# A change to a kernel

A Trainium2 kernel in raw Bass. Each change is traced through the code before it is run; then its result is given, and at the end why.

## The inputs

From the reference program:

~~~python
D_MODEL = 1024
BATCH = 1
SEQ = 512
DEPTH = 2
EPS = 1e-6
RWKV_HEADS = 8
RWKV_HEAD_DIM = 64
RWKV_DIM = RWKV_HEADS * RWKV_HEAD_DIM
DECAY_LORA = 64
AAA_LORA = 64
GATE_LORA = 160
RWKV_IN = 3 * RWKV_DIM + DECAY_LORA + AAA_LORA + GATE_LORA
GN_EPS = 64e-5
MLA_HEADS = 4
MLA_NOPE = 64
MLA_ROPE = 32
MLA_QK = MLA_NOPE + MLA_ROPE
MLA_V = 64
MLA_DIM = MLA_HEADS * MLA_V
Q_LORA = 192
KV_LORA = 128
MLA_IN = Q_LORA + KV_LORA + MLA_ROPE
ROPE_THETA = 10000.0
Q_BLOCK = 128
GMLP_GROUPS = 4
GMLP_GROUP_DIM = 64
GMLP_DIM = GMLP_GROUPS * GMLP_GROUP_DIM
CHUNK = 128
GMLP_IN = 2 * GMLP_DIM
N_IN = RWKV_IN + MLA_IN + GMLP_IN
D_MIX = RWKV_DIM + MLA_DIM + GMLP_DIM
MEM_TOKENS = 256
MEM_HEADS = 4
MEM_HEAD_DIM = 64
MEM_DIM = MEM_HEADS * MEM_HEAD_DIM
N_GROUPS = 4
EXPERTS_PER_GROUP = 8
N_EXPERTS = N_GROUPS * EXPERTS_PER_GROUP
TOP_K = 2
D_EXPERT = 512
MOE_BLOCK = 128
kernel_name = 'hybrid_rwkv7_mla_gmlp_memxattn_hmoe'
~~~

The reference program's inputs, by name, type and shape:

~~~text
x: float32 [1, 512, 1024]
mem: float32 [1, 256, 1024]
positions: int32 [1, 512]
norm_mix_g: float32 [2, 1024]
w_in: float32 [2, 1024, 2688]
shift_mu: float32 [2, 1824]
rwkv_w0: float32 [2, 512]
rwkv_w_up: float32 [2, 64, 512]
rwkv_a0: float32 [2, 512]
rwkv_a_up: float32 [2, 64, 512]
rwkv_g_up: float32 [2, 160, 512]
rwkv_k_k: float32 [2, 512]
rwkv_k_a: float32 [2, 512]
rwkv_r_k: float32 [2, 8, 64]
rwkv_ln_g: float32 [2, 512]
rwkv_ln_b: float32 [2, 512]
mla_q_norm_g: float32 [2, 192]
mla_w_uq: float32 [2, 192, 384]
mla_kv_norm_g: float32 [2, 128]
mla_w_ukv: float32 [2, 128, 512]
mla_q_g: float32 [2, 96]
mla_k_g: float32 [2, 96]
gmlp_v_norm_g: float32 [2, 256]
gmlp_ws: float32 [2, 4, 128, 128]
gmlp_b: float32 [2, 4, 128]
w_out: float32 [2, 1024, 1024]
mem_norm_g: float32 [1024]
mem_w_kv: float32 [1024, 512]
mem_k_g: float32 [64]
norm_mem_g: float32 [2, 1024]
mem_w_q: float32 [2, 1024, 256]
mem_q_g: float32 [2, 64]
mem_w_o: float32 [2, 256, 1024]
norm_ffn_g: float32 [2, 1024]
moe_w_group: float32 [2, 1024, 4]
moe_b_group: float32 [2, 4]
moe_w_expert: float32 [2, 1024, 32]
moe_b_expert: float32 [2, 32]
moe_w1: float32 [2, 32, 1024, 512]
moe_w3: float32 [2, 32, 1024, 512]
moe_w2: float32 [2, 32, 512, 1024]
~~~

## The kernel

This version passes the check below. Parts that the changes do not touch are left out, as marked.

~~~python
import numpy as np
import concourse.bass as bass
from concourse import mybir
from contextlib import ExitStack
F32 = mybir.dt.float32
I32 = mybir.dt.int32
ALU = mybir.AluOpType
ACT = mybir.ActivationFunctionType
AX = mybir.AxisListType.X
P = 128
DEPTH, SEQ, D = 2, 512, 1024
NT = SEQ // P
KD = D // P
MEM = 256
RC = 4
RH, RN = 8, 64
HEADS = 4
QK, NOPE, HALF = 96, 64, 16
NG, NE, EPG = 4, 32, 8
DE = 512
HM = DE // P
CAP = 64
# ... lines 23 to 44 left out
        self.sem, self.n = sem, 0
# ... lines 46 to 51 left out
def build(nc, xT_d, memT_d, pos_d, inv_d, colp_d, memcol_d, w_in_d, lora_d, gup_d, gup2_d, wuq_d, wukv_d, wsT_d,
          gb_d, w_out_d, wkv_d, wm_d, wr_d, br_d, we_d, out_d):
    ctx = ExitStack()
    with ctx:
        ys_d = nc.dram_tensor("expert_rows", (NE * CAP, D), F32, kind="Internal").ap()
        def sb(name, shape, dt=F32):
            return ctx.enter_context(nc.sbuf_tensor(name, shape, dt))
        stage = []
        held = [ExitStack()]
        def sem(name):
            stage.append(held[0].enter_context(nc.semaphore(name)))
            return stage[-1]
# ... lines 64 to 76 left out
        s_yg1 = [ctx.enter_context(nc.semaphore(f"first_rows_gathered{i}")) for i in range(NT)]
        s_yg2 = [ctx.enter_context(nc.semaphore(f"second_rows_gathered{i}")) for i in range(NT)]
# ... lines 79 to 84 left out
        B = [ctx.enter_context(nc.psum_tensor(f"bank{i}", [P, 512], F32)) for i in range(8)]
        xT = sb("xT", [P, KD, SEQ])
        hT = sb("hT", [P, KD, SEQ])
        ring = sb("ring", [P, 6, 4096])
        arena = sb("arena", [P, 10880])
        ident = sb("ident", [P, P])
        ones_mean = sb("ones_mean", [P, P])
        ones = sb("ones", [P, P])
        head_sum = sb("head_sum", [P, P])
        head_mean = sb("head_mean", [P, P])
        before = sb("before", [P, P])
# ... lines 96 to 104 left out
        epsc = sb("epsc", [P, 3])
# ... lines 106 to 114 left out
        memKT = sb("memKT", [P, 2, MEM])
# ... lines 116 to 136 left out
        def col(name, i=0):
            return colp[:, COLS[name] + i:COLS[name] + i + 1]
        def keep_busy(bank, n, w):
            for _ in range(n):
                nc.tensor.matmul(bank[:, 0:w], ident[:, :], mask4[:, 0:w // P, :], start=True, stop=True)
        s_par = layer_sem("params_loaded")
        s_sq, s_sqd = layer_sem("squares"), layer_sem("squares_summed")
        s_rt, s_h = layer_sem("norm_root"), layer_sem("h_ready")
        s_rr, s_rb = layer_sem("norm_factors"), layer_sem("norm_factors_spread")
# ... lines 146 to 152 left out
        rs4 = small[:, 624:628]
        def norm_squares(eng, n0, sqb, grown=None):
            for k in range(KD):
# ... lines 156 to 159 left out
                eng.activation(sqb[:, k % 2, :], xT[:, k, :], ACT.Square).then_inc(s_sq, 1)
            eng.activation(small[:, 628:629], epsc[:, 0:1], ACT.Sqrt)
# ... lines 162 to 168 left out
        def norm_mean(eng, n0, acc):
            eng.wait_ge(s_sqd, n0 * KD)
            for i in range(NT):
                last = nc.tensor.matmul(B[7][:, i:i + 1], acc[:, i * P:(i + 1) * P], ones_mean[:, 0:1],
                                        start=True, stop=True)
            last.then_inc(s_nm, 1)
        def norm_root(eng, n0):
# ... lines 176 to 190 stand in the diff
        def head_sums(bank, j, src, weight):
            return nc.tensor.matmul(bank[:, 2 * j:2 * j + 2], src, weight.rearrange("p (e n) -> p e n", e=2)
                                    [:, :, 0], start=True, stop=True)
        head_give = ring[:, 5, 1536:2048].rearrange("p (c n) -> p c n", c=RC)
        def heads_summed(bank, src):
            for c in range(RC):
                for i in range(NT):
                    last = nc.tensor.matmul(bank[32 * i:32 * i + 32, 0:P], head_pick[:, c, :],
                                            src[:, c, i * P:(i + 1) * P], start=c == 0, stop=c == RC - 1)
            return last
        def heads_given(bank, c, src):
            return nc.tensor.matmul(bank[:, :], head_give[:, c, :], src, start=True, stop=True)
        def root_by_tile(eng, out, src):
            for i in range(NT):
                rows = slice(32 * i, 32 * i + 32)
                last = eng.activation(out[rows, i * P:(i + 1) * P], src[rows, :], ACT.Sqrt)
            return last
        def head_spread(out, src):
            for e in range(2):
                last = nc.tensor.matmul(out[RN * e:RN * (e + 1), :], src[:, e:e + 1].to_broadcast([P, RN]),
# ... lines 211 to 216 stand in the diff
        def load_w_in(eng, lay, units):
            for c in units:
                c0, w = UNIT_AT[c], UNIT_W[c]
                eng.dma_start(ins_flat[c], w_in_d[lay, :, KD * c0:KD * (c0 + w)].rearrange("a p n -> p (a n)")
                              ).then_inc(s_win[c], 16)
        def load_columns(eng, lay):
            eng.dma_start(colp[:, :], colp_d[lay].rearrange("a p n -> p (a n)")).then_inc(s_col, 16)
        def token_squares(eng, i, done, means):
            if i >= 2:
                eng.wait_ge(means, i - 1)
            eng.activation(sqx[i % 2], xT[:, :, i * P:(i + 1) * P], ACT.Square).then_inc(done, 1)
# ... lines 228 to 239 stand in the diff
                    eng.indirect_dma_start(out=yg[k][i], out_offset=None, in_=ys_d,
                                           in_offset=bass.IndirectOffsetOnAxis(ap=slots_i[k][:, i:i + 1],
                                                                               axis=0)).then_inc((s_yg1, s_yg2)[k][i], 16)
        def combine_scale(eng, i, done):
            eng.wait_ge(s_yg1[i], 16 * done)
            eng.activation(yg[0][i], yg[0][i], ACT.Copy, scale=gate1[:, i:i + 1]).then_inc(s_cs, 1)
        def combine_pair(eng, i, done):
            eng.wait_ge(s_cs, i + 1)
            eng.wait_ge(s_yg2[i], 16 * done)
# ... lines 249 to 258 left out
        def combine_add(eng, i):
            eng.wait_ge(s_cf, i + 1)
            for half in range(2):
                x = xT[:, 4 * half:4 * half + 4, i * P:(i + 1) * P]
                eng.tensor_tensor(x, x, B[2 * i + half][:, :].rearrange("p (k t) -> p k t", k=4),
                                  ALU.add).then_inc(s_ca, 1)
        def combine_adds(eng, done):
            for i in range(NT):
# ... lines 267 to 272 stand in the diff
        s_vc = sem("dve_order")
        s_ac = sem("act_order")
        s_gp = sem("pool_order")
        s_done = sem("setup_done")
        s_msq = sem("mem_squares")
        s_mms = sem("mem_mean")
        s_mrt = sem("mem_root")
        s_mh = sem("mem_normed")
        s_mkv = sem("mem_kv")
        s_mev = sem("mem_kv_copied")
        s_mk2 = sem("mem_k_mean")
        vch, ach, gch = Chain(s_vc), Chain(s_ac), Chain(s_gp)
        s_im, s_ix, s_ik = sem("memory_loaded"), sem("x_loaded"), sem("w_kv_loaded")
        s_xsq, s_xms = sem("x_squares"), sem("x_means")
        memx = arena[:, 0:2048].rearrange("p (k t) -> p k t", k=KD)
        memh = arena[:, 2048:4096].rearrange("p (k t) -> p k t", k=KD)
        wkv = arena[:, 4096:8192].rearrange("p (k n) -> p k n", k=KD)
        msq = ring_view(5, 2048, 512).rearrange("p (c t) -> p c t", c=2)
        ksq = ring_view(5, 2560, 512).rearrange("p (c t) -> p c t", c=2)
        krs = ring_view(5, 3072, 512).rearrange("p (c t) -> p c t", c=2)
        memcol = small[:, 600:609]
        with nc.Block() as block:
            @block.sync
            def _(eng):
# ... lines 297 to 299 left out
                eng.dma_start(memcol, memcol_d).then_inc(s_in, 16)
                eng.dma_start(xT[:, :, :], xT_d).then_inc(s_ix, 16)
                load_columns(eng, slice(0, 1))
                eng.dma_start(wkv, wkv_d).then_inc(s_ik, 16)
# ... lines 304 to 361 left out
            def _(eng):
# ... lines 363 to 384 left out
                eng.wait_ge(s_mrt, 1)
                rs = small[:, 256:512]
                v(eng.reciprocal(rs, rs))
                for k in range(KD):
# ... lines 389 to 400 stand in the diff
                eng.wait_ge(s_im, 16)
                eng.wait_ge(s_gc, 1)
                for k in range(KD):
                    if k >= 2:
                        eng.wait_ge(s_mms, k - 1)
                    eng.activation(msq[:, k % 2, :], memx[:, k, :], ACT.Square).then_inc(s_msq, 1)
                eng.wait_ge(s_mms, KD)
                eng.activation(small[:, 256:512], B[0][:, 0:MEM], ACT.Sqrt, bias=epsc[:, 0:1]).then_inc(s_mrt, 1)
# ... lines 409 to 427 stand in the diff
                for k in range(KD):
                    eng.wait_ge(s_msq, k + 1)
# ... lines 430 to 442 stand in the diff
                    for k in range(KD):
                        last = nc.tensor.matmul(B[2 + i][:, 0:MEM], memh[:, k, i * P:(i + 1) * P],
                                                wkv[:, k, MEM:2 * MEM], start=k == 0, stop=k == KD - 1)
                    last.then_inc(s_mkv, 1)
# ... lines 447 to 453 stand in the diff
        vch, ach, gch = Chain(s_vc), Chain(s_ac), Chain(s_gp)
        for layer in range(DEPTH):
            lay = slice(layer, layer + 1)
            for chain in (vch, ach, gch):
                chain.n = 0
            if layer:
# ... lines 460 to 465 stand in the diff
            shd = nrm_acc
            dest = {12: lora, 13: gd, 14: t14, 15: cq2, 16: ckv, 17: uT[:, 0, :], 18: uT[:, 1, :]}
# ... lines 468 to 496 left out
            with nc.Block() as block:
                @block.sync
# ... lines 499 to 506 stand in the diff
                    eng.dma_start(wuq[:, :, :], wuq_d[lay].rearrange("a p k n -> p (a k) n")).then_inc(s_par, 16)
                    eng.dma_start(wukv[:, :], wukv_d[lay].rearrange("a p n -> p (a n)")).then_inc(s_par, 16)
                    eng.dma_start(wr[:, :, :], wr_d[lay].rearrange("a p k n -> p (a k) n")).then_inc(s_par, 16)
                    eng.dma_start(brb[:, :], br_d[lay].broadcast_to([P, NG + NE])).then_inc(s_par, 16)
                    eng.wait_ge(s_par, 16 * NPAR)
                @block.gpsimd
                def _(eng):
                    g = gch.on(eng)
                    if layer:
# ... lines 516 to 526 left out
                def _(eng):
                    a = ach.on(eng)
                    def evict(n):
# ... lines 530 to 535 left out
                                eng.wait_ge(s_sh, m - 1)
                            eng.activation(shp[:, m % 2, 1:SEQ + 1], B[n % 4][:, :], ACT.Copy).then_inc(s_pad, 1)
                        else:
# ... lines 539 to 551 stand in the diff
                    eng.activation(half0[:, 0:8], colp[:, COLS["w0"]:COLS["w0"] + 8], ACT.Copy, scale=0.5)
                    eng.wait_ge(s_sh, 1)
                    a(eng.activation(lora[0:64, :], lora[0:64, :], ACT.Tanh))
# ... lines 555 to 557 left out
                    for c in range(RC):
                        eng.wait_ge(s_ap, c + 1)
                        eng.activation(X4[:, c, :], B[4 + c][:, :], ACT.Tanh, scale=0.5,
                                       bias=half0[:, 4 + c:5 + c]).then_inc(s_ta, 1)
                    evict(6)
                    for c in range(RC):
                        eng.wait_ge(s_wp, c + 1)
                        eng.activation(X3[:, c, :], B[4 + c][:, :], ACT.Tanh, scale=0.5,
                                       bias=half0[:, c:c + 1]).then_inc(s_th, 1)
# ... lines 567 to 569 left out
                    eng.activation(flat(kk_sq), flat(X1), ACT.Square).then_inc(s_b2, 1)
# ... lines 571 to 594 left out
                def _(eng):
                    v = vch.on(eng)
                    order = [(n, j) for n, j in enumerate(TILE_ORDER) if TILE[j][3]]
                    def shift(m):
# ... lines 599 to 602 left out
                        eng.scalar_tensor_tensor(out=dest[j], in0=shd[:, :], scalar=col("mu", j),
                                                 in1=shp[:, m % 2, 1:SEQ + 1], op0=ALU.mult,
                                                 op1=ALU.add).then_inc(s_sh, 1)
                        eng.wait_ge(s_sh, m + 1)
                    if layer:
# ... lines 608 to 614 stand in the diff
                    for m in range(7):
                        shift(m)
                    eng.wait_ge(s_th, 4)
# ... lines 618 to 623 left out
                    for c in range(RC):
                        eng.tensor_scalar(X1[:, c, :], kT[:, c, :], col("k_k", c), None, ALU.mult).then_inc(s_b1, 1)
# ... lines 626 to 638 left out
                    eng.reciprocal(hf, hf).then_inc(s_b3, 1)
# ... lines 640 to 656 left out
                    for c in range(RC):
                        last = eng.tensor_scalar(X6[:, c, :], X4[:, c, :], col("k_a", c), half0[:, 8 + c:9 + c],
# ... lines 659 to 661 left out
                    for c in range(RC):
                        eng.scalar_tensor_tensor(out=X4[:, c, :], in0=rT[:, c, :], scalar=col("r_k", c),
# ... lines 664 to 673 left out
                        eng.wait_ge(s_bs, 2 + c)
                        v(eng.tensor_tensor(bonus[:, c, :], B[4 + c][:, :], vT[:, c, :], ALU.mult))
# ... lines 676 to 681 stand in the diff
                            nc.tensor.matmul(B[4 + c][:, :], lora_w[64:128, c * P:(c + 1) * P], lora[64:128, :],
                                             start=True, stop=True).then_inc(s_ap, 1)
# ... lines 684 to 704 left out
                    if layer:
                        keep_busy(B[7], 10, 4 * P)
                        combine_flip(eng, 0)
                        for i in range(NT):
# ... lines 709 to 716 stand in the diff
                        eng.wait_ge(s_win[unit], 16 * layer + 16)
                        if n >= 4:
                            eng.wait_ge(s_pad, n - 3)
                        for k in range(KD):
                            if n == 0:
                                eng.wait_ge(s_h, k + 1)
                            last = nc.tensor.matmul(B[n % 4][0:w, :], ins_units[unit][:, k, u0:u0 + w], hT[:, k, :],
# ... lines 724 to 727 left out
                    eng.wait_ge(s_win[5], 16 * layer + 16)
                    for i in range(NT):
                        n = NTILE + i
                        eng.wait_ge(s_pad, n - 3)
                        for k in range(KD):
                            last = nc.tensor.matmul(B[n % 4][:, 0:288], hT[:, k, i * P:(i + 1) * P],
# ... lines 734 to 737 left out
            big = [ring[:, n, :].rearrange("p (h m t) -> p h m t", h=RH, m=4) for n in range(2)]
            XU = [ring_view(2, 1024 * n, 1024).rearrange("p (h t) -> p h t", h=RH) for n in range(2)]
# ... lines 740 to 742 left out
            Vt, Bt, Kt = [[h_flat[:, 512 * (3 * n + q):512 * (3 * n + q) + 512] for n in range(2)] for q in range(3)]
# ... lines 744 to 746 left out
            Um = ring_view(4, 512, 512).rearrange("p (h t) -> p h t", h=RH)
# ... lines 748 to 763 left out
            s_wbc = sem("tril_ak_v_copied")
# ... lines 765 to 771 left out
            s_w, s_wc, s_u, s_uc = sem("w_done"), sem("w_copied"), sem("u_done"), sem("u_copied")
            s_y, s_yc, s_st, s_stc = sem("y_done"), sem("y_copied"), sem("state_done"), sem("state_kept")
# ... lines 774 to 796 left out
            with nc.Block() as block:
                @block.tensor
                def _(eng):
                    def outputs(n):
                        s, tok = n % 2, slice(n * P, (n + 1) * P)
                        for c in range(RC):
# ... lines 803 to 806 left out
                            for m, Z in ((3, fours(Vt[s])), (2, fours(flat(Um)))):
                                for e in range(2):
                                    rows = slice(64 * e, 64 * e + 64)
# ... lines 810 to 813 left out
                    for n0 in (0, 2):
                        turned, levels = 16 * (n0 // 2), 22 * (n0 // 2)
                        if n0:
                            eng.wait_ge(s_wbc, 2)
                            eng.wait_ge(s_stc, 2)
                            eng.wait_ge(s_lr, 1)
                        for s in range(2):
                            n = n0 + s
                            tok = slice(n * P, (n + 1) * P)
                            for c in range(RC):
# ... lines 824 to 826 left out
                                for e in range(2):
                                    rows = slice(64 * e, 64 * e + 64)
                                    last = nc.tensor.matmul(B[6 * s + e][:, c * P:(c + 1) * P], AT[rows, c, tok],
                                                            BT[rows, c, tok], start=True, stop=True)
# ... lines 831 to 834 left out
                                for m, (lt, rt) in enumerate(((kT, AT), (BT, rT), (kT, rT))):
                                    for e in range(2):
                                        rows = slice(64 * e, 64 * e + 64)
                                        last = nc.tensor.matmul(B[2 + (g + e) % 4][:, m * P:(m + 1) * P],
                                                                lt[rows, c, tok], rt[rows, c, tok], start=True,
# ... lines 840 to 842 left out
                        for s in range(2):
                            n = n0 + s
                            tok = slice(n * P, (n + 1) * P)
                            for q, src in enumerate((vT, BT, kT)):
                                i = 3 * n + q
                                if i >= 2:
                                    eng.wait_ge(s_tc, i - 1)
                                for c in range(RC):
# ... lines 851 to 856 stand in the diff
                            for q in range(4):
                                if L:
# ... lines 859 to 876 left out
                        for s in range(2):
                            for h in range(RH):
# ... lines 879 to 901 left out
                        for s in range(2):
                            n = n0 + s
                            tok = slice(n * P, (n + 1) * P)
# ... lines 905 to 913 left out
                            if n < NT - 1:
                                for h in range(RH):
                                    rows = slice(64 * (h % 2), 64 * (h % 2) + 64)
                                    hs = slice(h * 64, (h + 1) * 64)
                                    last = nc.tensor.matmul(B[5][rows, (h // 2) * 64:(h // 2) * 64 + 64],
# ... lines 919 to 922 left out
                            else:
                                eng.wait_ge(s_wbc, 1)
                            for h in range(RH):
# ... lines 926 to 934 stand in the diff
                                                     stop=False)
                                    nc.tensor.matmul(B[0][:, 2 * i:2 * i + 1], sq15[0:96, t], lat_w[0:96, 1:2],
# ... lines 937 to 951 stand in the diff
                    eng.memset(lat_w[:, 2:3], 1.0 / P)
                    gch.on(eng)(eng.memset(lat_w[:, 0:2], 1.0 / 192))
# ... lines 954 to 957 left out
                    for n0 in (0, 2):
                        if n0:
                            eng.wait_ge(s_xa, 22)
                        for R in HALVES:
                            g(eng.tensor_copy(XLc[R, :, :].rearrange("p h (a two) -> p h a two", two=2)[:, :, :, 1],
                                              eye[R, :].rearrange("p (a two) -> p a two", two=2)[:, :, 1]
                                              .unsqueeze(1).to_broadcast([64, 2 * RH, 32])))
# ... lines 965 to 972 left out
                def _(eng):
                    for n0 in (0, 2):
# ... lines 975 to 985 left out
                        if n0 == 0:
                            eng.activation(sq14, t14, ACT.Square).then_inc(s_l1, 1)
                            eng.activation(sq15[0:96, :], cq2[0:96, :], ACT.Square).then_inc(s_l1, 1)
                            eng.activation(sqkv, ckv, ACT.Square).then_inc(s_l1, 1)
# ... lines 990 to 992 left out
                            eng.activation(gsq, gv.rearrange("p i (g n) -> p (i g) n", n=RN),
                                           ACT.Square).then_inc(s_gq, 1)
                        else:
                            eng.wait_ge(s_lr, 1)
                            eng.activation(lat, lat, ACT.Sqrt, bias=epsc[:, 0:1]).then_inc(s_l3, 1)
                            eng.wait_ge(s_gs, 1)
                            eng.activation(g_rs, g_rs, ACT.Sqrt, scale=1.0 / RN, bias=epsc[:, 0:1]).then_inc(s_l3, 1)
# ... lines 1000 to 1005 left out
                        for s in range(2):
                            eng.wait_ge(s_wb, n0 + s + 1)
                            eng.activation(flat(Wm[s]), B[s][:, :], ACT.Copy).then_inc(s_wbc, 1)
# ... lines 1009 to 1013 left out
                        for s in range(2):
                            n = n0 + s
                            eng.wait_ge(s_u, n + 1)
                            eng.activation(flat(Um), B[2][:, :], ACT.Copy).then_inc(s_uc, 1)
# ... lines 1018 to 1025 left out
                def _(eng):
                    v = vch.on(eng)
                    k = 0
                    for n0 in (0, 2):
# ... lines 1030 to 1074 left out
                        for s in range(2):
                            k += 1
                            eng.wait_ge(s_t1, k)
                            eng.tensor_copy(T1j[0:64, RH * s:RH * s + RH, :],
                                            B[2 + s][0:64, :].rearrange("p (h t) -> p h t", h=RH)).then_inc(s_tm, 1)
                        for s in range(2):
                            eng.wait_ge(s_u1, k - 1 + s)
                            eng.tensor_copy(XU[s][0:64, :, 64:128],
                                            B[6 + s][0:64, :].rearrange("p (h t) -> p h t", h=RH)).then_inc(s_xa, 1)
                        for s in range(2):
                            n = n0 + s
                            if n:
                                eng.wait_ge(s_w, n)
                                eng.wait_ge(s_wbc, n + 1)
# ... lines 1089 to 1098 left out
                            eng.wait_ge(s_st, n + 1)
                            v(eng.tensor_tensor(Stmp, bu, Stmp, ALU.add))
                            for e in range(2):
                                rows = slice(64 * e, 64 * e + 64)
# ... lines 1103 to 1134 left out
            with nc.Block() as block:
# ... lines 1136 to 1144 left out
                def _(eng):
                    eng.dma_start(wsm, wsT_d[lay].rearrange("a p g n -> p (a g) n")).then_inc(s_gw, 16)
                    for half in range(2):
                        for c in range(2):
                            eng.dma_start(gbb[64 * half:64 * half + 64, c, :],
                                          gb_d[lay, 2 * c + half, :].broadcast_to([64, P])).then_inc(s_gb, 16)
                @block.tensor
                def _(eng):
# ... lines 1153 to 1158 stand in the diff
                        nc.tensor.matmul(B[c][:, :], gup_w[:, c * P:(c + 1) * P], gd, start=True, stop=False)
# ... lines 1160 to 1165 stand in the diff
                    for c in range(1, RC):
                        gate(c)
                @block.scalar
                def _(eng):
                    for c in range(RC):
                        eng.wait_ge(s_gn2, c + 1)
                        eng.activation(X1[:, c, :], rT[:, c, :], ACT.Square).then_inc(s_gn3, 1)
                    eng.activation(small[:, 628:629], epsc[:, 0:1], ACT.Sqrt)
# ... lines 1174 to 1177 left out
                def _(eng):
# ... lines 1179 to 1182 left out
                    for c in range(RC):
                        if c == 0:
                            eng.wait_ge(s_gn4, 1)
                            v(eng.tensor_scalar(gn_var, B[4][:, 0:P], 1.0 / RN, GN_EPS, ALU.mult, ALU.add))
                            eng.reciprocal(gn_var, gn_var).then_inc(s_gn6, 1)
# ... lines 1188 to 1227 left out
            def mla_out(eng, h):
                rows = slice(64 * (h % 2), 64 * (h % 2) + 64)
                eng.wait_ge(s_pv, h + 1)
                eng.activation(hT[rows, 4 + h // 2, :], B[4 + h % 2][rows, :], ACT.Copy).then_inc(s_oc, 1)
# ... lines 1232 to 1245 left out
            def pv(eng, h):
                rows = slice(64 * (h % 2), 64 * (h % 2) + 64)
# ... lines 1248 to 1254 left out
            with nc.Block() as block:
                @block.sync
                def _(eng):
# ... lines 1258 to 1260 left out
                    eng.dma_start(ring[:, 5, :], wm_d[lay].rearrange("a p n -> p (a n)")).then_inc(s_wm, 16)
                @block.scalar
                def _(eng):
# ... lines 1264 to 1270 left out
                    eng.activation(qk_sq, q_sb.rearrange("p i h n -> p (i h) n"), ACT.Square).then_inc(s_r1, 1)
                    for i in range(NT):
# ... lines 1273 to 1278 left out
                        if i == 1:
                            eng.wait_ge(s_r2, 1)
                            eng.activation(qk_rs[:, 0:16], qk_rs[:, 0:16], ACT.Sqrt, scale=1.0 / QK,
                                           bias=epsc[:, 0:1]).then_inc(s_r3, 1)
                    eng.wait_ge(s_upc, 8)
                    eng.activation(k_sq, k_sb.rearrange("p i h n -> p (i h) n")[:, :, 0:NOPE],
                                   ACT.Square).then_inc(s_r1, 1)
                    eng.wait_ge(s_r2, 2)
                    eng.activation(qk_rs[:, 16:32], qk_rs[:, 16:32], ACT.Sqrt, scale=1.0 / QK,
                                   bias=epsc[:, 0:1]).then_inc(s_r3, 1)
                    for z in range(8):
                        eng.wait_ge(s_qt, z + 1)
                        dst = (qT if z < 4 else kTm)[0:QK, z % 4, :]
                        eng.activation(dst, B[z % 6][0:QK, :], ACT.Copy,
                                       scale=col("q_g" if z < 4 else "k_g")[0:QK, :]).then_inc(s_qc, 1)
                    n = 0
                    for h in range(HEADS):
                        for i in range(NT):
# ... lines 1297 to 1300 left out
                            eng.activation(Pm[n % 2][:, 0:w], B[n % 2][:, 0:w], ACT.Exp, scale=SC,
                                           bias=mx[:, n:n + 1], accum_out=sm[:, n:n + 1]).then_inc(s_ex2, 1)
# ... lines 1303 to 1449 left out
            def pv_x(eng, h):
                rows = slice(64 * (h % 2), 64 * (h % 2) + 64)
# ... lines 1452 to 1464 left out
            def out_x(eng, h):
                rows = slice(64 * (h % 2), 64 * (h % 2) + 64)
# ... lines 1467 to 1474 left out
            with nc.Block() as block:
# ... lines 1476 to 1480 left out
                def _(eng):
# ... lines 1482 to 1517 left out
                    for h in range(HEADS):
                        rows = slice(64 * (h % 2), 64 * (h % 2) + 64)
# ... lines 1520 to 1548 left out
                def _(eng):
# ... lines 1550 to 1556 left out
                    eng.activation(xf, B[2][:, 0:16], ACT.Sqrt, bias=epsc[:, 0:1]).then_inc(s_q3, 1)
# ... lines 1558 to 1576 left out
                def _(eng):
                    v = vch.on(eng)
                    def add_out(first):
                        for c in range(KD):
                            eng.wait_ge(s_o, first + c + 1)
                            eng.tensor_tensor(xT[:, c, :], xT[:, c, :], B[c % 4][:, :], ALU.add).then_inc(s_or, 1)
# ... lines 1583 to 1587 left out
                    for c in range(2):
                        if c == 0:
                            eng.wait_ge(s_q3, 1)
                            eng.reciprocal(xf, xf).then_inc(s_q5, 1)
# ... lines 1592 to 1643 left out
            s_xg, s_mu, s_hr, s_th = sem("tokens_ready"), sem("up_done"), sem("up_copied"), sem("up_flipped")
# ... lines 1645 to 1650 left out
            with nc.Block() as block:
# ... lines 1652 to 1656 left out
                def _(eng):
                    norm_spread(eng, 2)
                    keep_busy(B[6], 3, P)
                    for k in range(KD):
                        eng.wait_ge(s_h, 2 * KD + k + 1)
# ... lines 1662 to 1789 left out
            GROUPS = NE // GE
# ... lines 1791 to 1793 left out
            with nc.Block() as block:
                @block.sync
                def _(eng):
                    eng.sem_inc(s_yo[0], 32)
                    eng.sem_inc(s_yo[1], 32)
                    def turn(g, u, ups, downs, first=False, last=False):
                        z, x = u % 2, 1 - u % 2
                        if ups:
# ... lines 1802 to 1804 left out
                            eng.wait_ge(s_mu, GE * g + (u + 2))
                            load_unit(eng, x, 1, GE * g + (u + 3), s_e[3 * x + 1])
                        if downs:
                            eng.wait_ge(s_dn, GE * g + (u + 1))
                            load_unit(eng, z, 2, GE * g + (u + 2), s_e[3 * z + 2])
# ... lines 1810 to 1817 stand in the diff
                    load_unit(eng, 0, 0, 2, s_e[0])
                    eng.wait_ge(s_ua, 2)
                    load_unit(eng, 1, 0, 3, s_e[3])
                    eng.wait_ge(s_mu, 1)
# ... lines 1822 to 1829 left out
                    for z in range(2):
                        eng.wait_ge(s_yo[z], 32 * (NE // 2 + 1))
# ... lines 1832 to 1887 left out
                def _(eng):
                    def up_out(g, u):
                        w = u % 2
                        eng.wait_ge(s_mu, GE * g + (u + 1))
# ... lines 1892 to 1971 left out
            with nc.If(n_more > 0):
                with nc.Fori(0, n_more) as j:
                    e = nc.values_load(smalli[0:1, bass.ds(16 + j, 1)], min_val=0, max_val=NE - 1)
                    b = nc.values_load(smalli[0:1, bass.ds(32 + j, 1)], min_val=1, max_val=SEQ // CAP - 1)
                    with nc.Block() as block:
# ... lines 1977 to 1982 left out
                        def _(eng):
# ... lines 1984 to 1998 left out
                            for k in range(KD):
                                rows = slice(CAP * (k // 4), CAP * (k // 4) + CAP)
# ... lines 2001 to 2043 left out
        with nc.Block() as block:
# ... lines 2045 to 2060 left out
            def _(eng):
                for i in range(NT):
                    eng.wait_ge(s_ca, 2 * i + 2)
                    eng.dma_start(out_d[:, :, i * P:(i + 1) * P], xT[:, :, i * P:(i + 1) * P]).then_inc(s_out, 16)
                eng.wait_ge(s_out, 16 * NT)
_F = np.float32
def pack(inputs):
# ... lines 2068 to 2085 left out
    memcol = np.concatenate([i["mem_norm_g"].reshape(8, P).T,
# ... lines 2087 to 2093 left out
    def rows(a):
# ... lines 2095 to 2130 left out
~~~

## The check

Each version is built for the chip and then run in the instruction-level simulator with its race detector on. The run must end, and the outputs must be finite and agree with the reference within bounds. A version can fail by a data race, a semaphore race, a deadlock, NaN or inf, wrong values, a read of memory that it has not written, or a refusal by the build. The simulator fills memory that was never written with NaN and refuses most reads of bytes that still belong to an earlier tile.

## Change 1, to the kernel above

~~~diff
--- before.py
+++ after.py
@@ -176,15 +176,15 @@
             eng.wait_ge(s_nm, n0)
             eng.activation(rs4, B[7][:, 0:NT], ACT.Sqrt, bias=epsc[:, 0:1]).then_inc(s_rt, 1)
         def norm_spread(eng, n0, bank=4):
-            eng.wait_ge(s_rr, n0 + 1)
+            eng.wait_ge(s_rr, NT + n0)
             for i in range(NT):
                 last = nc.tensor.transpose(B[bank][:, i * P:(i + 1) * P],
                                            rs4[:, i:i + 1].to_broadcast([P, P]), ident[:, :])
             last.then_inc(s_rb, 1)
         def norm_scale(eng, n0, gain, bank=4):
-            eng.wait_ge(s_rt, n0 + 1)
+            eng.wait_ge(s_rt, NT + n0)
             eng.reciprocal(rs4, rs4).then_inc(s_rr, 1)
-            eng.wait_ge(s_rb, n0 + 1)
+            eng.wait_ge(s_rb, n0)
             for k in range(KD):
                 eng.scalar_tensor_tensor(out=hT[:, k, :], in0=xT[:, k, :], scalar=col(gain, k), in1=B[bank][:, :],
                                          op0=ALU.mult, op1=ALU.mult).then_inc(s_h, 1)
@@ -211,6 +211,7 @@
                                         ident[:, :], start=True, stop=True)
             return last
         sqx = [arena[:, 8192 + 1024 * z:9216 + 1024 * z].rearrange("p (k t) -> p k t", k=KD) for z in range(2)]
+        rsx = arena[:, 10240:10752]
         gate1, gate2 = small[:, 20:24], small[:, 24:28]
         slots_i = [smalli[:, 4 * k:4 * k + 4] for k in range(2)]
         yg = [[arena[:, 2048 * i + 1024 * k:2048 * i + 1024 * k + 1024] for i in range(NT)] for k in range(2)]
@@ -228,12 +229,21 @@
         def token_means(eng, i, bank, done, means):
             eng.wait_ge(done, i + 1)
             for k in range(KD):
-                last = nc.tensor.matmul(bank[:, i:i + 1], sqx[i % 2][:, k, :], ones_mean[:, 0:1], start=k == 0,
+                last = nc.tensor.matmul(bank[:, i * P:(i + 1) * P], ones_mean[:, :], sqx[i % 2][:, k, :], start=k == 0,
                                         stop=k == KD - 1)
             last.then_inc(means, 1)
-        def token_root(eng, bank, means):
-            eng.wait_ge(means, NT)
-            eng.activation(rs4, bank[:, 0:NT], ACT.Sqrt, bias=epsc[:, 0:1]).then_inc(s_rt, 1)
+        def token_root(eng, i, bank, means):
+            eng.wait_ge(means, i + 1)
+            eng.activation(rsx[:, i * P:(i + 1) * P], bank[:, i * P:(i + 1) * P], ACT.Sqrt,
+                           bias=epsc[:, 0:1]).then_inc(s_rt, 1)
+        def token_factors(eng, i):
+            eng.wait_ge(s_rt, i + 1)
+            eng.reciprocal(rsx[:, i * P:(i + 1) * P], rsx[:, i * P:(i + 1) * P]).then_inc(s_rr, 1)
+        def token_scale(eng, gain):
+            eng.wait_ge(s_rr, NT)
+            for k in range(KD):
+                eng.scalar_tensor_tensor(out=hT[:, k, :], in0=xT[:, k, :], scalar=col(gain, k), in1=rsx,
+                                         op0=ALU.mult, op1=ALU.mult).then_inc(s_h, 1)
         def combine_gather(eng):
             for i in range(NT):
                 for k in range(2):
@@ -267,6 +277,8 @@
                 combine_pair(eng, i, done)
                 if i:
                     combine_add(eng, i - 1)
+                if done < DEPTH and i >= 2:
+                    token_factors(eng, i - 2)
             combine_add(eng, NT - 1)
         s_in = sem("inputs_loaded")
         s_gc = sem("pool_const")
@@ -389,12 +401,9 @@
                     eng.scalar_tensor_tensor(out=memh[:, k, :], in0=memx[:, k, :], scalar=memcol[:, k:k + 1],
                                              in1=rs, op0=ALU.mult, op1=ALU.mult).then_inc(s_mh, 1)
                 eng.wait_ge(s_col, 16)
-                norm_scale(eng, 0, "g_mix", 6)
-                eng.wait_ge(s_mrt, 2)
-                v(eng.reciprocal(krs, krs))
-                for c in range(2):
-                    eng.scalar_tensor_tensor(out=memKT[:, c, :], in0=B[c][:, 0:MEM], scalar=memcol[:, 8:9],
-                                             in1=krs[:, c, :], op0=ALU.mult, op1=ALU.mult).then_inc(s_mev, 1)
+                for i in range(NT):
+                    token_factors(eng, i)
+                token_scale(eng, "g_mix")
             @block.scalar
             def _(eng):
                 a = ach.on(eng)
@@ -409,19 +418,18 @@
                 eng.wait_ge(s_ix, 16)
                 for i in range(NT):
                     token_squares(eng, i, s_xsq, s_xms)
-                token_root(eng, B[7], s_xms)
+                    if i:
+                        token_root(eng, i - 1, B[1], s_xms)
+                token_root(eng, NT - 1, B[1], s_xms)
                 eng.wait_ge(s_done, 1)
                 a(eng.activation(sinT[:, :, :], small[:, 32:96].rearrange("p (i j) -> p i j", i=NT), ACT.Sin))
                 a(eng.activation(cosT[:, :, :], small[:, 160:224].rearrange("p (i j) -> p i j", i=NT), ACT.Sin))
                 for c in range(2):
                     eng.wait_ge(s_mkv, c + 1)
-                    eng.activation(ksq[:, c, :], B[c][:, 0:MEM], ACT.Square).then_inc(s_msq, 1)
+                    eng.activation(ksq[:, c, :], B[4 + c][:, 0:MEM], ACT.Square).then_inc(s_msq, 1)
                 for i in range(2):
                     eng.wait_ge(s_mkv, 3 + i)
                     eng.activation(memV[:, i, :], B[2 + i][:, 0:MEM], ACT.Copy).then_inc(s_mev, 1)
-                eng.wait_ge(s_mk2, 2)
-                eng.activation(krs[:, 0, :], B[4][:, 0:MEM], ACT.Sqrt, bias=epsc[:, 0:1])
-                eng.activation(krs[:, 1, :], B[5][:, 0:MEM], ACT.Sqrt, bias=epsc[:, 0:1]).then_inc(s_mrt, 1)
             @block.tensor
             def _(eng):
                 eng.wait_ge(s_gc, 1)
@@ -430,13 +438,13 @@
                     nc.tensor.matmul(B[0][:, 0:MEM], ones_mean[:, :], msq[:, k % 2, :], start=k == 0,
                                      stop=k == KD - 1).then_inc(s_mms, 1)
                 for i in range(NT):
-                    token_means(eng, i, B[7], s_xsq, s_xms)
-                norm_spread(eng, 0, 6)
+                    token_means(eng, i, B[1], s_xsq, s_xms)
+                keep_busy(B[5], 6, P)
                 eng.wait_ge(s_ik, 16)
                 eng.wait_ge(s_mh, KD)
                 for c in range(2):
                     for k in range(KD):
-                        last = nc.tensor.matmul(B[c][:, 0:MEM], wkv[:, k, c * P:(c + 1) * P], memh[:, k, :],
+                        last = nc.tensor.matmul(B[4 + c][:, 0:MEM], wkv[:, k, c * P:(c + 1) * P], memh[:, k, :],
                                                 start=k == 0, stop=k == KD - 1)
                     last.then_inc(s_mkv, 1)
                 for i in range(2):
@@ -447,7 +455,7 @@
                 eng.wait_ge(s_msq, KD + 2)
                 eng.wait_ge(s_gc, 2)
                 for c in range(2):
-                    nc.tensor.matmul(B[4 + c][:, 0:MEM], head_mean[:, :], ksq[:, c, :], start=True,
+                    nc.tensor.matmul(B[6 + c][:, 0:MEM], head_mean[:, :], ksq[:, c, :], start=True,
                                      stop=True).then_inc(s_mk2, 1)
         end_stage()
         s_vc, s_ac, s_gp = layer_sem("dve_order_l"), layer_sem("act_order_l"), layer_sem("pool_order_l")
@@ -460,6 +468,8 @@
                 s_cs, s_cb, s_cf, s_ca = (sem("rows_scaled"), sem("combined"), sem("combine_flipped"),
                                           sem("combine_added"))
                 s_xsq, s_xms = sem("x_squares"), sem("x_means")
+            if not layer:
+                s_kr, s_kd = sem("memory_key_roots"), sem("memory_keys_done")
             s_pj, s_pad, s_sh = sem("proj_done"), sem("proj_copied"), sem("proj_shifted")
             nrm_sq = arena[:, 8704:9728].rearrange("p (a t) -> p a t", a=2)
             nrm_acc = arena[:, 9728:10240]
@@ -499,8 +509,8 @@
                 def _(eng):
                     if layer:
                         load_columns(eng, lay)
-                        eng.wait_ge(s_yg2[NT - 1], 16 * layer)
-                        load_w_in(eng, lay, (0, 2, 4, 5))
+                        eng.wait_ge(s_yg1[NT - 1], 16 * layer)
+                        load_w_in(eng, lay, (1, 0, 2, 4, 5))
                     eng.dma_start(lora_w[:, :], lora_d[lay].rearrange("a p n -> p (a n)")).then_inc(s_par, 16)
                     eng.dma_start(gup_w[:, :], gup_d[lay].rearrange("a p n -> p (a n)")).then_inc(s_par, 16)
                     eng.dma_start(gup2_w[:, :], gup2_d[lay].rearrange("a p n -> p (a n)")).then_inc(s_par, 16)
@@ -539,13 +549,18 @@
                             eng.activation(dest[j][0:w, :], B[n % 4][0:w, :], ACT.Copy).then_inc(s_pad, 1)
                     if layer:
                         eng.activation(small[:, 628:629], epsc[:, 0:1], ACT.Sqrt)
-                        combine_scale(eng, 0, layer)
                         for i in range(NT):
-                            if i < NT - 1:
-                                combine_scale(eng, i + 1, layer)
+                            combine_scale(eng, i, layer)
+                        for i in range(NT):
                             eng.wait_ge(s_ca, 2 * i + 2)
                             token_squares(eng, i, s_xsq, s_xms)
-                        token_root(eng, B[0], s_xms)
+                            if i:
+                                token_root(eng, i - 1, B[0], s_xms)
+                        token_root(eng, NT - 1, B[0], s_xms)
+                    if not layer:
+                        for c in range(2):
+                            eng.activation(krs[:, c, :], B[6 + c][:, 0:MEM], ACT.Sqrt,
+                                           bias=epsc[:, 0:1]).then_inc(s_kr, 1)
                     evict(0)
                     evict(1)
                     eng.wait_ge(s_col, 16 * layer + 16)
@@ -608,7 +623,15 @@
                         combine_adds(eng, layer)
                     eng.wait_ge(s_col, 16 * layer + 16)
                     if layer:
-                        norm_scale(eng, 0, "g_mix")
+                        for i in (NT - 2, NT - 1):
+                            token_factors(eng, i)
+                        token_scale(eng, "g_mix")
+                    else:
+                        for c in range(2):
+                            eng.wait_ge(s_kr, c + 1)
+                            v(eng.reciprocal(krs[:, c, :], krs[:, c, :]))
+                            eng.scalar_tensor_tensor(out=memKT[:, c, :], in0=B[4 + c][:, 0:MEM], scalar=memcol[:, 8:9],
+                                                     in1=krs[:, c, :], op0=ALU.mult, op1=ALU.mult).then_inc(s_kd, 1)
                     v(eng.tensor_scalar(half0[:, 8:12], colp[:, COLS["k_a"]:COLS["k_a"] + 4], -1.0, 1.0,
                                         ALU.mult, ALU.add))
                     eng.wait_ge(s_gp, 1)
@@ -676,6 +699,8 @@
                 @block.tensor
                 def _(eng):
                     def lora_a():
+                        if not layer:
+                            eng.wait_ge(s_kd, 2)
                         eng.wait_ge(s_par, 16 * NPAR)
                         eng.wait_ge(s_sh, 1)
                         for c in range(RC):
@@ -709,8 +734,7 @@
                             if i < NT - 1:
                                 combine_flip(eng, i + 1)
                             token_means(eng, i, B[0], s_xsq, s_xms)
-                        norm_spread(eng, 0)
-                        keep_busy(B[1], 3, P)
+                        keep_busy(B[1], 6, P)
                     between = {5: lora_a, 6: lora_decay, 10: kk_sums, 11: kk_spread, NTILE + 1: bonus_sums}
                     for n, j in enumerate(TILE_ORDER):
                         u0, w, unit, _s = TILE[j]
@@ -851,6 +875,9 @@
                                     last = nc.tensor.transpose(B[i % 2][:, c * P:(c + 1) * P], src[:, c, tok],
                                                                ident[:, :])
                                 last.then_inc(s_tr, 1)
+                                if i > 3 * n0:
+                                    keep_busy(B[6], 1, 2 * P)
+                        keep_busy(B[6], 2, 2 * P)
                         eng.wait_ge(s_tc, 3 * n0 + 6)
                         eng.wait_ge(s_gm, RH * n0 + 2 * RH)
                         for L in range(5):
@@ -926,9 +953,18 @@
                                 last = nc.tensor.matmul(B[2][:, h * 64:(h + 1) * 64], XU[s][:, h, :], Wm[s][:, h, :],
                                                         start=True, stop=True)
                             last.then_inc(s_u, 1)
+                            eng.wait_ge(s_uc, n + 1)
+                            if n < NT - 1:
+                                for h in range(RH):
+                                    rows = slice(64 * (h % 2), 64 * (h % 2) + 64)
+                                    last = nc.tensor.matmul(B[3][rows, (h // 2) * 64:(h // 2) * 64 + 64],
+                                                            Bt[s][:, h * 64:(h + 1) * 64], Um[:, h, :], start=True,
+                                                            stop=True)
+                                last.then_inc(s_st, 1)
                             if n == 0:
                                 eng.wait_ge(s_lw, 1)
                                 eng.wait_ge(s_l1, 3)
+                                eng.wait_ge(s_wbc, 2)
                                 for i in range(NT):
                                     t = slice(i * P, (i + 1) * P)
                                     nc.tensor.matmul(B[0][:, 2 * i:2 * i + 1], sq14[:, t], lat_w[:, 0:1], start=True,
@@ -937,15 +973,9 @@
                                                      start=False, stop=True)
                                     last = nc.tensor.matmul(B[0][:, 2 * i + 1:2 * i + 2], sqkv[:, t], lat_w[:, 2:3],
                                                             start=True, stop=True)
+                                    if i % 2:
+                                        keep_busy(B[1], 1, 4 * P)
                                 last.then_inc(s_l2, 1)
-                            eng.wait_ge(s_uc, n + 1)
-                            if n < NT - 1:
-                                for h in range(RH):
-                                    rows = slice(64 * (h % 2), 64 * (h % 2) + 64)
-                                    last = nc.tensor.matmul(B[3][rows, (h // 2) * 64:(h // 2) * 64 + 64],
-                                                            Bt[s][:, h * 64:(h + 1) * 64], Um[:, h, :], start=True,
-                                                            stop=True)
-                                last.then_inc(s_st, 1)
                         outputs(n0 + 1)
                 @block.gpsimd
                 def _(eng):
@@ -1153,6 +1183,7 @@
                     for c in range(RC):
                         nc.tensor.matmul(B[c][:, :], head_mean[:, :], rT[:, c, :], start=True,
                                          stop=True).then_inc(s_gn1, 1)
+                    keep_busy(B[5], 3, 2 * P)
                     eng.wait_ge(s_gn3, RC)
                     heads_summed(B[4], X1).then_inc(s_gn4, 1)
                     def gate(c):
@@ -1160,6 +1191,7 @@
                         nc.tensor.matmul(B[c][:, :], gup2_w[:, c * P:(c + 1) * P], sg2, start=False,
                                          stop=True).then_inc(s_gg, 1)
                     gate(0)
+                    keep_busy(B[6], 3, 2 * P)
                     eng.wait_ge(s_gn5, 1)
                     for c in range(RC):
                         heads_given(B[4 + c], c, gn_rs).then_inc(s_gn7, 1)
@@ -1810,8 +1842,6 @@
                         if last and u == GE - 2 and layer < DEPTH - 1:
                             eng.wait_ge(s_ua, NE)
                             load_w_in(eng, slice(layer + 1, layer + 2), (3,))
-                            eng.wait_ge(s_mu, NE - 1)
-                            load_w_in(eng, slice(layer + 1, layer + 2), (1,))
                         eng.wait_ge(s_ys, GE * g + (u + 3))
                         store_rows(eng, z, GE * g + u)
                     eng.wait_ge(s_ua, 1)
~~~

### Trace

1. Hunks in order.
- `norm_spread` and `norm_scale` thresholds become `NT + n0` on s_rr and s_rt, and `n0` on s_rb.
- `rsx` is new, at arena 10240:10752.
- `token_means` writes 128 columns per tile. `token_root` is per tile. `token_factors` and `token_scale` are new.
- `combine_adds` calls `token_factors(i - 2)`.
- Setup: token means move from B[7] to B[1], memory K from B[0..1] to B[4..5], and its head means from B[4..5] to B[6..7]. The key scaling leaves for layer 0. `keep_busy(B[5], 6, P)` is added.
- Stage semaphores s_kr and s_kd are added for layer 0.
- Unit 1 of w_in loads at the next layer's start with the other units, whose wait is now for s_yg1[3] instead of s_yg2[3].
- ACT in layer 1 does all four scales first, then squares and roots.
- The chunk stage gets fillers on B[6] and B[1]. The state matmul moves ahead of the latent sums. A wait for s_wbc 2 is added.
- The group norm stage gets fillers on B[5] and B[6].
- The MoE stage loses its unit 1 load and the s_mu wait before it.

2. Norm counters. The first norm gives s_rt 4 increments from `token_root` and s_rr 4 from `token_factors`; s_rb gets none. Norm 1 has `norm_root` raise s_rt to 5, and `norm_scale` waits for NT+1 = 5. Its reciprocal makes s_rr 5, where `norm_spread` waits for 5, and the spread makes s_rb 1 for a wait of 1. Norm 2 gives 6, 6 and 2. s_h still gets KD per norm. The old first-norm threshold of 1 in both setup and layer 1 implies that these semaphores restart per layer. The counts agree.

3. Can the layer 1 combine loop lock up?
- DVE at i=2 does pair 2 and add 1, then `wait_ge(s_rt, 1)`. ACT reaches root 0 after `wait_ge(s_ca, 4)`, met by add 1, and squares 1. PE's means 0 needs flip 1 and s_xsq 1, both available.
- DVE at i=3 does pair 3 and add 2, then waits for s_rt 2. Root 1 follows squares 2, whose waits are s_ca 6 (add 2) and s_xms 1. Flip 2 precedes means 1 on PE and needs only pair 2.
- Tiles 2 and 3 follow after add 3. ACT's four scales wait only for s_yg1.
- The final combine has done = 2, so it adds no factors. There is no cycle.

4. Bytes of `rsx`. It ends at 10752 in an arena of 10880. sqx ends at 10240 and nrm_acc is 9728:10240, so neither overlaps. ACT writes each 128-column slice, s_rt orders DVE's reciprocal, and `wait_ge(s_rr, NT)` orders the in-place results before `token_scale`. All operands are fp32, with in1 now in SBUF, which is legal. Proj n=0 waits for s_h 8 on its last k, so evictions come after the reads of `rsx`. Whether `combine_pair` uses these bytes is left out.

5. Who reads the token means bank, and when? In setup ACT runs squares 0, squares 1, root 0, squares 2, root 1, squares 3, root 2, root 3. PE runs means 0, 1, 2, 3, each behind `eng.wait_ge(done, i + 1)`.
- Squares 1 increments s_xsq to 2, and PE may then start means 1: eight matmuls into B[1][:, 128:256].
- ACT goes straight on to root 0. Its wait is `wait_ge(means, 1)`, met by means 0. It reads B[1][:, 0:128].
- Nothing makes means 1 wait for root 0: PE waits only on s_xsq, and the increment for squares 1 precedes root 0 in ACT's queue. Nothing makes root 0 wait for means 1 either, since that would be s_xms 2.

The columns are disjoint, but each access covers all four quadrants of one bank. The Trainium skill's PSUM page says that a TensorE write and a ScalarE read in the same bank and quadrant collide even at disjoint columns, and asks for guarding by bank. The earlier version read only after `wait_ge(means, NT)`, so its single root came after every write.

6. Do later trips close that? Squares 2 waits for s_xms 1 only. Its s_xsq 3 releases means 2 while ACT issues root 1, whose wait is s_xms 2. Squares 3 releases means 3 beside root 2. Root 3 alone follows all writes. The two accesses are released by nearly the same event, so overlap is likely. Layer 1 repeats the pattern on B[0]: squares i releases means i, and root i-1 reads B[0]. Its s_ca waits order only `combine_add` reads before squares i. This is a finding.

7. DVE's `token_factors` touches only SBUF, so it adds no bank access. Means 0 in layer 1 overwrites B[0] after add 0, through s_ca 2 and s_xsq 1, so that older read is safe. `keep_busy(B[1], 6, P)` also follows add 0.

8. Setup filler. `keep_busy(B[5], ...)` reads ident and mask4 after `eng.wait_ge(s_gc, 1)`. Whether mask4 is written before that increment is left out. The later K matmuls overwrite B[5] on the same PE queue with start=True.

9. Moved memory keys. PE fills B[6..7] in setup. Layer 0 ACT reads them in the next Block and raises s_kr; DVE waits c+1, reciprocates through `v`, scales from B[4+c] and raises s_kd. `lora_a` waits for s_kd 2 before writing B[4..7], and early projections use B[0..3]. The banks are guarded. The ring slot 5 bytes of krs may meet a hidden load; the deciding lines are not printed. Any hidden s_mev wait that counted DVE's two increments is likewise not visible.

10. Chunk stage. The s_st matmul needs only s_uc n+1, and ACT makes both s_wbc copies before its u copies, so s_wbc 2 cannot cycle. That wait also protects B[1] from its filler. B[6] fillers start from the second transpose group; the evacuation wait for gram bank B[6] is left out.

11. Weight loads. Unit 1 still gets one increment of 16 per layer, with s_win waiting for 32 in layer 1. The gathers land in the arena (yg), so s_yg1 in place of s_yg2 exposes no printed buffer. The group norm fillers on B[5] and B[6] are followed by same-queue writes to those banks.

12. Weighing. The one fault shown by printed lines is the unordered ScalarE read beside TensorE writes in B[1] during setup, met first, and again in B[0] in layer 1. The hidden mask4, B[6] and ring questions are weaker. The values would agree if bank conflicts at disjoint columns went unreported, and that is the main way to a pass. The forecast is a race report on the PSUM bank.

Verdict before the run: it fails with a data race (chance of passing: 32 in 100).

### Result

The version failed with a data race.

~~~text
PsumBankConflict: PSUM bank conflict (core 0): Activation READ(bank1) and the earlier PE WRITE(bank1) both use PSUM bank 1, partitions 0-31, and nothing orders them: the earlier instruction is PE instruction #24 and engine Activation is only synchronized with PE instructions through #16.
Prior Instruction I-331 :  PE Matmult out=[dt.float32@bank1_set+128:[[512, 128], [1, 128]]] in=[dt.float32@arena_set+10112:[[10880, 128], [1, 128]], dt.float32@ones_mean_set:[[128, 128], [1, 128]]] start_tensor_calc=False stop_tensor_calc=True tile_size=(128, 128) tile_position=(0, 0)  update:S[x_means]++1
Current Instruction I-271 : ACT Activation wait:S[x_means]>=1 out=[dt.float32@arena_set+10240:[[10880, 128], [1, 128]]] in=[dt.float32@bank1_set:[[512, 128], [1, 128]], dt.float32@epsc_set:[[3, 128], [1, 1]], 1, 0] func=ActivationFunctionType.Sqrt  update:S[norm_root]++1
~~~

## Trying a fix

Steps 5 and 6 found it. PE #24, I-331, is the last matmul of means 1, at bank1+128. Root 0, I-271, reads bank1 after `x_means` 1, which covers PE only through #16. Tiles need alternating banks: B[0]/B[1] in setup, B[0]/B[2] in layer 1, where B[1] takes the filler.

~~~diff
--- before.py
+++ after.py
@@ -420,5 +420,5 @@
                     token_squares(eng, i, s_xsq, s_xms)
                     if i:
-                        token_root(eng, i - 1, B[1], s_xms)
+                        token_root(eng, i - 1, B[(i - 1) % 2], s_xms)
                 token_root(eng, NT - 1, B[1], s_xms)
                 eng.wait_ge(s_done, 1)
@@ -439,5 +439,5 @@
                                      stop=k == KD - 1).then_inc(s_mms, 1)
                 for i in range(NT):
-                    token_means(eng, i, B[1], s_xsq, s_xms)
+                    token_means(eng, i, B[i % 2], s_xsq, s_xms)
                 keep_busy(B[5], 6, P)
                 eng.wait_ge(s_ik, 16)
@@ -556,6 +556,6 @@
                             token_squares(eng, i, s_xsq, s_xms)
                             if i:
-                                token_root(eng, i - 1, B[0], s_xms)
-                        token_root(eng, NT - 1, B[0], s_xms)
+                                token_root(eng, i - 1, B[2 * ((i - 1) % 2)], s_xms)
+                        token_root(eng, NT - 1, B[2], s_xms)
                     if not layer:
                         for c in range(2):
@@ -734,5 +734,5 @@
                             if i < NT - 1:
                                 combine_flip(eng, i + 1)
-                            token_means(eng, i, B[0], s_xsq, s_xms)
+                            token_means(eng, i, B[2 * (i % 2)], s_xsq, s_xms)
                         keep_busy(B[1], 6, P)
                     between = {5: lora_a, 6: lora_decay, 10: kk_sums, 11: kk_spread, NTILE + 1: bonus_sums}
~~~

Means i+1 now uses the other bank. Means i+2 returns to root i's bank only after squares i+2, which ACT issues behind root i. Setup B[0] was read before squares 0; in layer 1, s_ca 4 frees B[2] before squares 1. No count changes. The remaining risk is a fault hidden so far: the moved memory keys in ring slot 5, the chunk fillers on B[6], or `rsx` against unseen combine code. Chance of passing: 76 in 100.

The patched version failed with a data race.

~~~text
RaceCondition: Single-core race (core 0)
READ(mask4) without proper synchronization with prior op WRITE(mask4) which is Pool instruction #21, but this READ is only synchronized with Pool instructions through #12.
Prior Instruction I-102 :  PL Memset wait:S[pool_order]>=15 out=[dt.float32@mask4_set:[[512, 128], [1, 512]]] mode=Const constant=1065353216  update:S[pool_order]++1
Current Instruction I-350 :  PE Matmult out=[dt.float32@bank5_set:[[512, 128], [1, 128]]] in=[dt.float32@mask4_set:[[512, 128], [1, 128]], dt.float32@ident_set:[[128, 128], [1, 128]]] start_tensor_calc=True stop_tensor_calc=True tile_size=(128, 128) tile_position=(0, 0) 
~~~

### A second try, on top of the first

The run shows the bank conflict gone; a second fault that it hid now shows. PE I-350 writes bank5 and reads `mask4` and `ident`: it is `keep_busy(B[5], 6, P)`, which the change added to setup. Pool #21, I-102, a memset of `mask4` that waits for `pool_order` 15, is the prior write, while PE is synchronized with Pool only through #12. Step 8 left this open. PE's printed waits up to the filler include `s_gc` 1 and none that reaches Pool #21. The filler must read finished constants. Waiting for `s_gc` 2 would rest on a left-out line and could hold the filler back. `ones_mean` was already read by the token means just before on PE, so it serves as both operands. The other added fillers run in later Blocks, where Pool's setup has ended.

~~~diff
--- before.py
+++ after.py
@@ -440,5 +440,6 @@
                 for i in range(NT):
                     token_means(eng, i, B[i % 2], s_xsq, s_xms)
-                keep_busy(B[5], 6, P)
+                for _ in range(6):
+                    nc.tensor.matmul(B[5][:, 0:P], ones_mean[:, :], ones_mean[:, :], start=True, stop=True)
                 eng.wait_ge(s_ik, 16)
                 eng.wait_ge(s_mh, KD)
~~~

The six matmuls keep their count, width and bank but read only `ones_mean`, which the memory and token means use without a report. Nothing reads B[5] before the key matmuls overwrite it on the same queue, and no semaphore changes. The risk lies later: key factors in ring slot 5 during layer 0, the chunk fillers on B[6] before the printed `s_gm` wait, and `rsx` beside left-out combine lines. These keep the forecast moderate. Chance of passing: 70 in 100.

The patched version passed the check.

The run confirms both patches together: with alternating banks each root is ordered against the writes to its bank, and the setup filler reads finished `ones_mean`. The write of `ones_mean` is on a left-out line, so that it is finished by then rests on the earlier reads and the passing run. The two patches cure both faults, add no wait, and give up neither the per-tile roots nor the filler, whose operands alone change. The layer 1 half was not tested alone, and the patched version was not run on a chip. No other printed place needs mending.

## Why change 1 failed

The rule for the first fault comes from the Trainium skill's PSUM page and from the simulator's bank check: two engines must be ordered by bank and partitions, so disjoint columns do not help. Before the change, `eng.wait_ge(means, NT)` put the single root after every write.

The second fault is a read that nothing orders after the write of its operand. A reader on another engine must be ordered after the last earlier write of each operand, and an earlier count from the same writer does not cover its later writes. Before the change, setup had no such filler there.

On a chip the first fault does harm if the bank accesses overlap: the PSUM page measured `PSUM_COLLISION` for a TensorE write against a ScalarE read, even at disjoint columns, with colliding reads mostly returning wrong data.

The trace in hindsight. The forecast was right for the first report. Step 5 decided it and named the very pair reported.

Step 6's second site, B[0] in layer 1, was not reached by the failing run. By the code it is the same fault, and the patched version removes it with B[0] and B[2] in turn.

Step 8 left open whether mask4 is written before PE's filler reads it, and step 12 ranked that doubt as weaker. The first try's run showed it to be a real fault, and that try's forecast did not list it among its risks. The patched version's passing run reports nothing for the doubts of steps 4, 9 and 10 on unprinted lines.

To carry over. When one read after all matmuls is split into a read per tile, check that each ScalarE or VectorE read of a PSUM bank is ordered against every later tile's TensorE write to the same partitions of that bank, whatever columns each one uses. When a filler is moved or added early, check that every operand it reads has been written by then.
